# A change to a kernel

A Trainium2 kernel in raw Bass. Each change is traced through the code before it is run; then its result is given, and at the end why.

## The inputs

From the reference program:

~~~python
D_MODEL = 1024
BATCH = 1
SEQ = 128
DEPTH = 2
DEC_BATCH = 1
DEC_SEQ = 256
PAST_LEN = 128
GRID_W = 64
HA = 4
DA = 64
HB = 4
DKB = 64
DVB = 128
RET_CHUNK = 64
HC = 4
DC = 128
NA_ROWS = 8
NA_COLS = 16
N_BRANCH = 3
BRANCH_W = 512
PEER_HEADS = 8
PEER_NKEYS = 128
PEER_DKEY = 256
PEER_TOPK = 16
PEER_N = PEER_NKEYS * PEER_NKEYS
PEER_TOKEN_BLOCK = 128
Q_BLOCK = 128
ROPE_BASE = 10000.0
EPS = 1e-6
IN_WIDTHS = (HA * 2 * DA, HA * 2 * DA, HA * 2 * DA, HB * DKB, HB * DKB, HB * DVB, 2 * HB * DVB,
             HC * DC, HC * DC, HC * DC, N_BRANCH * D_MODEL)
IN_TOTAL = sum(IN_WIDTHS)
kernel_name = "hybrid_diffusion_prefix_trunk"
_drawn_inputs = setup_inputs
def setup_inputs(seed: int = 0) -> dict:
    key = jax.random.key(seed)
    ks = jax.random.split(key, 26)
    f32 = jnp.float32
    nrm = lambda k, s, sc=1.0: jax.random.normal(k, s, f32) * sc
    dec_logit = jnp.log(2.0 ** (5.0 + jnp.arange(HB, dtype=f32)) - 1.0)
    return {
        "x_prompt": nrm(ks[0], (BATCH, SEQ, D_MODEL)),
        "x_sample": nrm(ks[1], (DEC_BATCH, DEC_SEQ, D_MODEL)),
        "c": nrm(ks[2], (DEC_BATCH, D_MODEL)),
        "cache_diff_k": nrm(ks[3], (DEC_BATCH, DEPTH, HA, PAST_LEN, 2 * DA)),
        "cache_diff_v": nrm(ks[4], (DEC_BATCH, DEPTH, HA, PAST_LEN, 2 * DA)),
        "cache_na_k": nrm(ks[5], (DEC_BATCH, DEPTH, HC, PAST_LEN, DC)),
        "cache_na_v": nrm(ks[6], (DEC_BATCH, DEPTH, HC, PAST_LEN, DC)),
        "state_ret": nrm(ks[7], (DEC_BATCH, DEPTH, 2, HB, DKB, DVB)),
        "c_ctx": nrm(ks[8], (D_MODEL,)),
        "w_mod": nrm(ks[9], (DEPTH, D_MODEL, 6 * D_MODEL), 0.5 * D_MODEL ** -0.5),
        "b_mod": nrm(ks[10], (DEPTH, 6 * D_MODEL), 0.01),
        "norm1": 1.0 + nrm(ks[11], (DEPTH, D_MODEL), 0.01),
        "w_in": nrm(ks[12], (DEPTH, D_MODEL, IN_TOTAL), D_MODEL ** -0.5),
        "diff_lambda": nrm(ks[13], (DEPTH, 4, DA), 0.1),
        "diff_gn": 1.0 + nrm(ks[14], (DEPTH, 2 * DA), 0.01),
        "ret_decay": dec_logit + nrm(ks[15], (DEPTH, 2, HB), 0.1),
        "ret_gn": 1.0 + nrm(ks[16], (DEPTH, DVB), 0.01),
        "na_bias": nrm(ks[17], (DEPTH, HC, 2 * NA_ROWS - 1, 2 * NA_COLS - 1), 0.02),
        "w_branch": nrm(ks[18], (DEPTH, N_BRANCH, BRANCH_W, D_MODEL), BRANCH_W ** -0.5),
        "w_out": nrm(ks[19], (DEPTH, D_MODEL, D_MODEL), D_MODEL ** -0.5),
        "norm2": 1.0 + nrm(ks[20], (DEPTH, D_MODEL), 0.01),
        "peer_wq": nrm(ks[21], (DEPTH, D_MODEL, PEER_HEADS * PEER_DKEY), D_MODEL ** -0.5),
        "peer_subkeys": nrm(ks[22], (DEPTH, 2, PEER_NKEYS, PEER_DKEY // 2), (PEER_DKEY // 2) ** -0.5),
        "peer_u": nrm(ks[23], (DEPTH, PEER_N, D_MODEL), D_MODEL ** -0.5),
        "peer_v": nrm(ks[24], (DEPTH, PEER_N, D_MODEL), PEER_HEADS ** -0.5),
        "norm_f": 1.0 + nrm(ks[25], (D_MODEL,), 0.01),
    }
def setup_inputs(seed=0):
    import zlib
    import numpy as np
    out = dict(_drawn_inputs(seed))
    spreads = {}
    factors = {'norm1': 4.727,
     'diff_lambda': 5.85,
     'diff_gn': 8.0,
     'ret_gn': 8.0,
     'na_bias': 58.342,
     'norm2': 34.698,
     'norm_f': 31.112,
     'cache_na_k': 8.0,
     'cache_na_v': 8.0}
    for name, (base, spread) in spreads.items():
        noise = np.random.default_rng([zlib.crc32(name.encode()), seed]).standard_normal(out[name].shape)
        drawn = base * np.exp(spread * noise) if base else spread * noise
        out[name] = jnp.asarray(drawn.astype(out[name].dtype))
    for name, factor in factors.items():
        out[name] = (out[name] * factor).astype(out[name].dtype)
    return out
~~~

## The kernel

This version passes the check below. Parts that the changes do not touch are left out, as marked.

~~~python
from contextlib import ExitStack, contextmanager
import math
import numpy as np
import concourse.bass as bass
from concourse import mybir
F32 = mybir.dt.float32
F32R = mybir.dt.float32r
U32 = mybir.dt.uint32
ALU = mybir.AluOpType
ACT = mybir.ActivationFunctionType
AX_X = mybir.AxisListType.X
P = 128
D = 1024
KD = D // P
DEPTH = 2
NT = 3
TOK = NT * P
LAT = 256
CTX = 128
GRID_W = 64
H = 4
DH = 128
EPS = 1e-6
NEG = -1e30
QA, KA, VA, QB, KB, VB, GB, QC, KC, VC, MG = 0, 512, 1024, 1536, 1792, 2048, 2560, 3584, 4096, 4608, 5120
MIX_W = MG
IN_TOTAL = 8192
NB = 3
BW = 512
PH = 8
NK = 128
TOPK = 16
SLOTS = PH * TOPK
UNIT = 2048
RAW = 4
SPL = 2
C_ID = 0
C_D0 = C_ID + P
C_M0 = C_D0 + 4 * 128
C_IO = C_M0 + 2 * 128
C_NM = C_IO + NK
C_QE = C_NM + 64
C_KE = C_QE + 512
C_COS = C_KE + 2
C_SIN = C_COS + 128
C_LAM = C_SIN + 128
C_ST = C_LAM + 2 * DEPTH
C_DS = C_ST + TOPK
# ... lines 49 to 55 stand in the diff
def constants():
    c = np.zeros((P, C_ALL), np.float32)
    i = np.arange(P)
    c[:, C_ID:C_ID + P] = np.eye(P)
    diff = (i[None, :] - i[:, None]).astype(np.float64)
    c[:, C_D0:C_D0 + 128] = np.maximum(diff, 0)
    c[:, C_D0 + 128:C_D0 + 256] = 128 + diff
    c[:, C_D0 + 256:C_D0 + 384] = np.maximum(-diff, 0)
    c[:, C_D0 + 384:C_D0 + 512] = 128 - diff
    c[:, C_M0:C_M0 + 128] = diff >= 0
    c[:, C_M0 + 128:C_M0 + 256] = diff <= 0
    c[:, C_IO:C_IO + NK] = np.arange(NK)[None, :]
    cq, ck = i % GRID_W, np.arange(GRID_W)
    cs = np.clip(cq - 8, 0, GRID_W - 16)[:, None]
    c[:, C_NM:C_NM + 64] = np.where((ck >= cs) & (ck < cs + 16), 0.0, NEG)
    c[:, C_QE:C_QE + 256] = np.arange(256) + 1
    c[:, C_QE + 256:C_QE + 512] = LAT - np.arange(256)
    c[:, C_KE] = CTX - 1 - i
    c[:, C_KE + 1] = i
    half = 32
    freqs = np.float32(10000.0) ** (-np.arange(0, half, 2, dtype=np.float32) / np.float32(half))
    for t in range(2):
        tok = t * P + i
        for a, pos in enumerate((tok // GRID_W, tok % GRID_W)):
            ang = (pos.astype(np.float32)[:, None] * freqs).astype(np.float32).astype(np.float64)
            o = t * 64 + a * 32
            c[:, C_COS + o:C_COS + o + 16] = c[:, C_COS + o + 16:C_COS + o + 32] = np.cos(ang)
            c[:, C_SIN + o:C_SIN + o + 16] = -np.sin(ang)
            c[:, C_SIN + o + 16:C_SIN + o + 32] = np.sin(ang)
    c[:, C_ST:C_ST + TOPK] = STARTS
    c[:, C_DS:C_DS + TOPK] = np.diff([0] + STARTS)
    c[:, C_EPS] = EPS
    for l in range(DEPTH):
        lam = 0.8 - 0.6 * math.exp(-0.3 * l)
        c[:, C_LAM + 2 * l] = lam
        c[:, C_LAM + 2 * l + 1] = 1.0 - lam
    return c
def sbuf(nc, name, shape, dt=F32):
    return nc.sbuf_tensor(f"{name}_{nc.next_id()}", shape, dt)
def psum(nc, name, shape, dt=F32):
    return nc.psum_tensor(f"{name}_{nc.next_id()}", shape, dt)
class Chain:
    def __init__(self, eng, sem):
        self.eng, self.sem, self.n = eng, sem, 0
    def __call__(self, ins):
        self.n += 1
        ins.then_inc(self.sem, 1)
        self.eng.wait_ge(self.sem, self.n)
@contextmanager
def stage(nc, *names):
    with ExitStack() as ctx:
        sems = [ctx.enter_context(nc.semaphore(f"{n}_{nc.next_id()}")) for n in names]
        yield sems
        for s in sems:
            nc.sync.sem_clear(s)
        nc.all_engine_barrier()
class Buffers:
    pass
def mixed(ap):
    return ap.rearrange("p (i k r) -> p k i r", i=4, k=KD)
def blocks(ap):
    return ap.rearrange("p (k i r) -> p k i r", i=4, k=KD)
def at(l, ap):
    names = " ".join("bcdefg"[:len(ap.shape) - 1])
    first = names.split(" ")[0]
    return ap[bass.ds(l, 1)].rearrange(f"a {names} -> (a {first}) {names[len(first) + 1:]}".strip())
def product(pe, out, ah, al, bh, bl, first, last):
    pe.matmul(out, ah, bh, start=first, stop=False, skip_group_check=True)
# ... lines 124 to 142 left out
                sp.dma_start(cond[KD:16, :], a["c"].rearrange("a (k p) -> (a k) p", p=P)).then_inc(loaded, 16)
                sp.dma_start(b.cst[:, :], a["const"]).then_inc(loaded, 16)
                sp.dma_start(b.x[:, 0, :], a["x_prompt"][0]).then_inc(loaded, 16)
                sp.dma_start(b.x[:, 1:3, :], a["x_sample"][0].rearrange("(t p) d -> p t d", p=P)).then_inc(loaded, 16)
                for l in range(DEPTH):
                    for r in range(4):
                        for h in range(H):
                            rows = a["na_pad"][l, h, 7 - r:11 - r, :]
                            src = bass.AP(tensor=rows.tensor, offset=rows.offset + 63,
                                          ap=[[127, 4], [-1, 64], [1, 64]])
                            dst = b.bias[l, 64 * (r % 2):64 * (r % 2) + 64, r // 2, h, :]
                            sp.dma_start(dst.rearrange("p (j n) -> j p n", j=4), src).then_inc(biases, 16)
                sp.wait_ge(loaded, 5 * 16)
                sp.wait_ge(biases, DEPTH * 4 * H * 16)
            @block.scalar
            def _(act):
                act.wait_ge(loaded, 5 * 16)
                act.activation(cond[:, :], cond[:, :], ACT.Silu).then_inc(silu_done, 1)
            @block.tensor
            def _(pe):
                pe.wait_ge(silu_done, 1)
                pe.transpose(ps[:, 0:16], cond[:, :], b.ident[0:16, 0:16]).then_inc(turned, 1)
            @block.vector
            def _(dve):
                dve.wait_ge(turned, 1)
                dve.tensor_copy(b.cnd[:, :, :], ps[:, 0:16].rearrange("p (c k) -> p k c", c=2)).then_inc(copied, 1)
def load_modulation(sp, b, a, l, chunks, landed, used):
    w = at(l, a["w_mod"]).rearrange("(q k p) n -> q p k n", p=P, k=4)
    for n in range(2 * chunks):
        if n >= RAW:
            sp.wait_ge(used, n - RAW + 1)
        sp.dma_start(b.wraw[:, n % RAW, :].rearrange("p (k n) -> p k n", k=4),
                     w[n % 2][:, :, (n // 2) * 512:(n // 2) * 512 + 512]).then_inc(landed[n % RAW], 16)
def multiply_modulation(pe, b, acc, chunk, landed, used, kept):
    if chunk >= 2:
        pe.wait_ge(kept, chunk - 1)
    for k in range(KD):
        n = 2 * chunk + k // 4
        if k % 4 == 0:
            pe.wait_ge(landed[n % RAW], 16 * (n // RAW + 1))
        last = pe.matmul(acc[0:2, chunk % 2, :], b.cnd[:, k, :], b.wraw[:, n % RAW, (k % 4) * 512:(k % 4) * 512 + 512],
                         start=(k == 0), stop=(k == KD - 1), skip_group_check=True)
        if k % 4 == 3:
            last.then_inc(used, 1)
def keep_modulation(act, rows, acc, chunk, used, kept, written):
    act.wait_ge(used, 2 * chunk + 2)
    if chunk >= 2:
        act.wait_ge(written[chunk % 2], 16 * (chunk // 2))
    act.activation(rows[:, chunk % 2, :], acc[0:2, chunk % 2, :], ACT.Copy).then_inc(kept, 1)
def store_modulation(eng, b, rows, chunk, kept, written):
    eng.wait_ge(kept, chunk + 1)
    eng.dma_start(b.mods[:, chunk * 512:chunk * 512 + 512], rows[:, chunk % 2, :]).then_inc(written[chunk % 2], 16)
def first_modulation(nc, b, a):
    with ExitStack() as ctx:
        rows = ctx.enter_context(sbuf(nc, "mod_rows", [2, 2, 512], F32))
        acc = ctx.enter_context(psum(nc, "mod_acc", [P, 2, 512], F32))
        with stage(nc, *[f"landed{j}" for j in range(RAW)], "used", "kept", "written0", "written1") as (
                *landed, used, kept, written0, written1), nc.Block() as block:
            written = (written0, written1)
            @block.sync
            def _(sp):
                load_modulation(sp, b, a, 0, MOD_CHUNKS, landed, used)
            @block.tensor
            def _(pe):
                for chunk in range(MOD_CHUNKS):
                    multiply_modulation(pe, b, acc, chunk, landed, used, kept)
            @block.scalar
            def _(act):
                for chunk in range(MOD_CHUNKS):
                    keep_modulation(act, rows, acc, chunk, used, kept, written)
                    store_modulation(act, b, rows, chunk, kept, written)
                for w in written:
                    act.wait_ge(w, 16 * MOD_CHUNKS // 2)
def norm(nc, b, a, l, which):
    PARTS = (0, 1, 3, 4)
    MB = len(PARTS) * KD
    with ExitStack() as ctx:
        xn = ctx.enter_context(sbuf(nc, "xn", [P, NT, D], F32))
        h = ctx.enter_context(sbuf(nc, "h", [P, KD, TOK], F32))
        st = ctx.enter_context(sbuf(nc, "norm_stats", [P, 4, NT], F32))
        ps = ctx.enter_context(psum(nc, "ps_norm", [P, NT * 2, 512], F32))
        if which == 0:
            rows = ctx.enter_context(sbuf(nc, "mod_all", [3, 4 * D], F32))
            nrm = ctx.enter_context(sbuf(nc, "norm_rows", [16, P], F32))
            cols = ctx.enter_context(sbuf(nc, "mod_cols", [P, 3 * MB + 16], F32))
            one = ctx.enter_context(sbuf(nc, "one_plus", [P, 2, KD, 2], F32))
            pc = ctx.enter_context(psum(nc, "ps_cols", [P, 512], F32))
        with stage(nc, "squared", "dve_done", "rooted", "scaled", "turned", "h_done", "hi_done", "lo_done",
                   "mods_in", "mods_turned") as (
                squared, dve_done, rooted, scaled, turned, h_done, hi_done, lo_done, mods_in, mods_turned), nc.Block() as block:
            if which == 0:
                @block.sync
                def _(sp):
                    bias = at(l, a["b_mod"]).rearrange("(a n) -> a n", a=1)
                    for row, src in enumerate((b.mods[0:1], b.mods[1:2], bias)):
                        sp.dma_start(rows[row:row + 1, 0:2 * D], src[:, 0:2 * D]).then_inc(mods_in, 16)
                        for part in (3, 4):
                            sp.dma_start(blocks(rows[row:row + 1, (part - 1) * D:part * D]),
                                         mixed(src[:, part * D:part * D + D])).then_inc(mods_in, 16)
                    sp.dma_start(nrm[0:KD, :], at(l, a["norm1"]).rearrange("(k p) -> k p", p=P)).then_inc(mods_in, 16)
                    sp.dma_start(nrm[KD:16, :].rearrange("k (i r) -> k i r", i=4),
                                 at(l, a["norm2"]).rearrange("(i k r) -> k i r", i=4, k=KD)).then_inc(mods_in, 16)
                    sp.wait_ge(mods_in, 11 * 16)
            @block.scalar
            def _(act):
                for t in range(NT):
                    act.activation(xn[:, t, :], b.x[:, t, :], ACT.Square,
                                   accum_out=st[:, 0, t:t + 1]).then_inc(squared, 1)
                act.wait_ge(dve_done, 1)
                act.activation(st[:, 2, :], st[:, 1, :], ACT.Sqrt).then_inc(rooted, 1)
                for t in range(NT):
                    act.wait_ge(h_done, t + 1)
                    act.activation(b.hhi[:, :, t * P:t * P + P], h[:, :, t * P:t * P + P],
                                   ACT.Copy).then_inc(hi_done, 1)
            @block.vector
            def _(dve):
                link = Chain(dve, dve_done)
                dve.wait_ge(squared, NT)
                link(dve.tensor_scalar(st[:, 1, :], st[:, 0, :], 1.0 / D, EPS, ALU.mult, ALU.add))
                dve.wait_ge(rooted, 1)
                link(dve.reciprocal(st[:, 3, :], st[:, 2, :]))
                for t in range(NT):
                    dst, src = (blocks(xn[:, t, :]), mixed(b.x[:, t, :])) if which else (xn[:, t, :], b.x[:, t, :])
                    dve.tensor_scalar(dst, src, st[:, 3, t:t + 1], None, ALU.mult).then_inc(scaled, 1)
                if which == 0:
                    dve.wait_ge(mods_turned, 1)
                    link(dve.tensor_copy(cols[:, :], pc[:, 0:3 * MB + 16]))
                    m = cols[:, 0:3 * MB].rearrange("p (g k c) -> p g k c", g=4, k=KD)
                    for s in range(2):
                        last = dve.tensor_tensor(b.shift[:, s], m[:, 2 * s, :, 0:2],
                                                 m[:, 2 * s, :, 2:3].to_broadcast([P, KD, 2]), ALU.add)
                        last = dve.tensor_tensor(one[:, s], m[:, 2 * s + 1, :, 0:2],
                                                 m[:, 2 * s + 1, :, 2:3].to_broadcast([P, KD, 2]), ALU.add)
                    link(last)
                    link(dve.tensor_scalar(one[:, :, :, :], one[:, :, :, :], 1.0, None, ALU.add))
                    for s in range(2):
                        last = dve.tensor_tensor(
                            b.scale[:, s], one[:, s],
                            cols[:, 3 * MB + KD * s:3 * MB + KD * s + KD].unsqueeze(2).to_broadcast([P, KD, 2]),
                            ALU.mult)
                    link(last)
                for t in range(NT):
                    dve.wait_ge(turned, t + 1)
# ... lines 286 to 309 left out
def project(nc, b, a, l):
    N = MIX_W // 512
    w = at(l, a["w_in"]).rearrange("(q k p) n -> q p k n", p=P, k=4)
    with ExitStack() as ctx:
        acc = ctx.enter_context(psum(nc, "proj_acc", [P, 2 * NT, 512], F32))
        with stage(nc, *[f"landed{j}" for j in range(RAW)], "high", "split", "multiplied", "stored",
# ... lines 316 to 320 left out
            def _(sp):
                def load(it, j):
                    sp.dma_start(b.wraw[:, j, :].rearrange("p (k n) -> p k n", k=4),
                                 w[j % 2][:, :, bass.ds(it * 1024 + (j // 2) * 512, 512)]).then_inc(landed[j], 16)
                for j in range(4):
                    load(0, j)
# ... lines 327 to 331 left out
                with sp.Fori(1, N // 2) as it:
                    for j in range(4):
                        sp.wait_ge(split, it * 4 + (j + 1))
                        load(it, j)
# ... lines 336 to 418 left out
def attention(nc, b, a, l):
# ... lines 420 to 426 left out
    with ExitStack() as ctx:
# ... lines 428 to 457 left out
        with stage(nc, "diff_loaded", "na_loaded", "written", "turned", "turns_copied", "scored_d", "scored_n",
# ... lines 459 to 461 left out
                diff_loaded, na_loaded, written, turned, turns_copied, scored_d, scored_n, dve_done, shifted_d,
# ... lines 463 to 469 left out
            def _(sp):
                for i, (ck, cv, loaded) in enumerate((("cache_diff_k", "cache_diff_v", diff_loaded),
# ... lines 472 to 481 left out
                for out, col in (("o_diff_k", KA), ("o_diff_v", VA), ("o_na_k", KC), ("o_na_v", VC)):
                    sp.dma_start(at(l, a[out][0]).rearrange("h s d -> s h d"),
                                 b.proj[:, 0, col:col + 512].rearrange("p (h d) -> p h d", h=H)).then_inc(written, 16)
                sp.wait_ge(written, 64)
# ... lines 486 to 627 left out
            def _(pe):
# ... lines 629 to 672 left out
                def values(u, kind):
# ... lines 674 to 679 left out
                    for i, vi in enumerate(v):
# ... lines 681 to 700 left out
def retention(nc, b, a, l):
    PR = H // 2
    with ExitStack() as ctx:
# ... lines 704 to 722 left out
        with stage(nc, "loaded", "written", "turned", "turns_copied", "scored", "dve_done", "mats", "ends",
                   "masked", "s_decayed", "o_done", "o_copied", "k_scaled", "states", "s_out", "edges", "q_ready",
                   "squared", "rooted", "silu_done", "gate_ready") as (
                loaded, written, turned, turns_copied, scored, dve_done, mats, ends, masked, s_decayed, o_done,
# ... lines 727 to 729 left out
            def _(sp):
# ... lines 731 to 735 left out
                for d in range(2):
                    sp.dma_start(at(l, a["o_state"][0])[d].rearrange("h k v -> k h v"), so[:, d, :, :])\
                        .then_inc(written, 16)
                sp.wait_ge(written, 32)
# ... lines 740 to 849 left out
            def _(pe):
# ... lines 851 to 864 left out
                def add(h):
# ... lines 866 to 875 left out
                    for (d, t), blks in terms.items():
                        out = po[:, d, t * P:t * P + P]
                        for i, (blk, vt) in enumerate(blks):
# ... lines 879 to 1058 left out
def key_scores(nc, b, a, l):
    w = at(l, a["peer_wq"]).rearrange("(i k r) n -> i r k n", i=4, k=KD)
    G = 2 * PH
    with ExitStack() as ctx:
# ... lines 1063 to 1071 left out
        with stage(nc, *[f"landed{j}" for j in range(RAW)], "keys_in", "k_turned", "k_copied",
# ... lines 1073 to 1111 left out
            def _(dve):
                link = Chain(dve, dve_done)
                for g in range(G):
                    s = [pss[:, g % 2, t * P:t * P + P] for t in range(NT)]
                    v, ix = b.best[:, :, g, :], b.index[:, :, g, :]
# ... lines 1117 to 1146 left out
                    pe.wait_ge(k_copied, 1)
                    if g >= 2:
                        pe.wait_ge(picked, g - 1)
                    for t in range(NT):
                        r = slice(t * P, t * P + P)
                        last = pe.matmul(pss[:, g % 2, r], q[:, g % 2, r], skt[:, g % 2, :], start=True, stop=True,
                                         skip_group_check=True)
                    last.then_inc(scored, 1)
                pe.wait_ge(keys_in, 16)
                for i in range(2):
                    last = pe.transpose(tp[:, i * P:i * P + P], sk[:, i, :], b.ident)
                last.then_inc(k_turned, 1)
                query(0)
                for g in range(1, G):
                    query(g)
                    score(g - 1)
                score(G - 1)
def choose(nc, b, a, nl):
    HH = NT * PH
    CHUNKS = MOD_CHUNKS - MOD_BESIDE
    wide = [P, SLOTS, TOPK]
    with ExitStack() as ctx:
        sb = lambda n, s, dt=F32: ctx.enter_context(sbuf(nc, n, s, dt))
        ixf = sb("key_index_f", [P, HH, 2, TOPK])
        d1 = sb("index_steps", [P, HH, TOPK])
        cand = sb("sums", [P, HH, NSUM])
        best = sb("best_sums", [P, HH, TOPK])
        pos = sb("best_pos", [P, HH, TOPK], U32)
        posf = sb("best_pos_f", [P, HH, TOPK])
        off = sb("best_column", [P, NT, SLOTS])
        code = sb("code", [P, NT, 2, SLOTS], U32)
        codef = sb("code_f", [P, NT, 3, SLOTS])
        ge = sb("row_reached", [P, SLOTS, TOPK])
        eq = sb("column_equal", [P, 2, SLOTS, TOPK])
        out = sb("slots", [P, NT, 3, SLOTS])
        e = sb("exps", [P, HH, TOPK])
        st = sb("gate_stats", [P, 2, HH])
        rows = sb("mod_rows", [2, 2, 512])
        acc = ctx.enter_context(psum(nc, "mod_acc", [P, 2, 512], F32))
        pt = ctx.enter_context(psum(nc, "ps_slots", [P, NT, 512], F32))
        with stage(nc, *[f"landed{j}" for j in range(RAW)], "used", "kept", "written0", "written1", "dve_done", "ask",
                   "expd", "compared", "picked", "ready", "turned", "slots_in") as (
                *landed, used, kept, written0, written1, dve_done, ask, expd, compared, picked, ready, turned,
                slots_in), nc.Block() as block:
            written = (written0, written1)
            @block.sync
            def _(sp):
                load_modulation(sp, b, a, nl, CHUNKS, landed, used)
            @block.tensor
            def _(pe):
                for chunk in range(CHUNKS):
                    multiply_modulation(pe, b, acc, chunk, landed, used, kept)
                for t in range(NT):
                    pe.wait_ge(ready, t + 1)
                    for i in range(3):
                        last = pe.transpose(pt[:, t, i * P:i * P + P], out[:, t, i, :], b.ident)
                    last.then_inc(turned, 1)
            @block.scalar
            def _(act):
                for chunk in range(CHUNKS):
                    keep_modulation(act, rows, acc, chunk, used, kept, written)
                    store_modulation(act, b, rows, chunk, kept, written)
                    if chunk == 3:
                        act.wait_ge(ask, 1)
                        act.activation(e[:, :, :], e[:, :, :], ACT.Exp).then_inc(expd, 1)
                for t in range(NT):
                    act.wait_ge(turned, t + 1)
                    r = slice(t * P, t * P + P)
                    src = pt[:, t, 0:3 * P].rearrange("p (i n) -> p i n", i=3)
                    act.activation(b.slots[:, 0:3, r], src, ACT.Copy).then_inc(slots_in, 1)
                    act.activation(b.slots[:, 3:5, r], src[:, 0:2], ACT.Copy, scale=-1.0).then_inc(slots_in, 1)
                for w in written:
                    act.wait_ge(w, 16 * CHUNKS // 2)
            @block.gpsimd
            def _(pool):
                for t in range(NT):
                    pool.wait_ge(compared, t + 1)
                    by_head = eq[:, t % 2].rearrange("p (h k) j -> p h k j", h=PH)
                    pool.tensor_tensor(by_head, by_head, ixf[:, PH * t:PH * t + PH, 1, :].unsqueeze(2)
                                       .to_broadcast([P, PH, TOPK, TOPK]), ALU.mult).then_inc(picked, 1)
            @block.vector
            def _(dve):
                link = Chain(dve, dve_done)
                v = b.best[:, :, :, :].rearrange("p t (h s) n -> p (t h) s n", s=2)
                v1, v2 = v[:, :, 0, :], v[:, :, 1, :]
                for i in range(5):
                    n = ROWS[i]
                    last = dve.tensor_tensor(cand[:, :, STARTS[i]:STARTS[i] + n],
                                             v1[:, :, i:i + 1].to_broadcast([P, HH, n]), v2[:, :, 0:n], ALU.add)
                last = dve.tensor_tensor(cand[:, :, STARTS[5]:STARTS[8]].rearrange("p h (i j) -> p h i j", j=2),
                                         v1[:, :, 5:8].unsqueeze(3).to_broadcast([P, HH, 3, 2]),
                                         v2[:, :, 0:2].unsqueeze(2).to_broadcast([P, HH, 3, 2]), ALU.add)
                last = dve.tensor_tensor(cand[:, :, STARTS[8]:NSUM], v1[:, :, 8:16],
                                         v2[:, :, 0:1].to_broadcast([P, HH, 8]), ALU.add)
                link(last)
                for r in range(2):
                    o = slice(8 * r, 8 * r + 8)
                    for h in range(HH):
                        last = dve.max(best[:, h, o], cand[:, h, :])
                    link(last)
                    for h in range(HH):
                        last = dve.max_index(pos[:, h, o], best[:, h, o], cand[:, h, :])
                    link(last)
                    if r == 0:
                        for h in range(HH):
                            last = dve.match_replace(cand[:, h, :], best[:, h, o], cand[:, h, :], -3.0e38)
                        link(last)
                dve.tensor_tensor(e[:, :, :], best[:, :, :], best[:, :, 0:1].to_broadcast([P, HH, TOPK]),
                                  ALU.subtract).then_inc(ask, 1)
                dve.tensor_copy(ixf[:, :, :, :], b.index[:, :, :, :].rearrange("p t (h s) n -> p (t h) s n", s=2))
                link(dve.tensor_copy(posf[:, :, :], pos[:, :, :]))
                dve.tensor_copy(d1[:, :, 0:1], ixf[:, :, 0, 0:1])
                link(dve.tensor_tensor(d1[:, :, 1:TOPK], ixf[:, :, 0, 1:TOPK], ixf[:, :, 0, 0:TOPK - 1], ALU.subtract))
                link(dve.scalar_tensor_tensor(d1[:, :, :], d1[:, :, :], 64.0,
                                              b.cst[:, C_DS:C_DS + TOPK].unsqueeze(1).to_broadcast([P, HH, TOPK]),
                                              ALU.mult, ALU.add))
                def second_index(t):
                    dve.wait_ge(picked, t + 1)
                    dve.tensor_reduce(out[:, t, 2, :], eq[:, t % 2], AX_X, ALU.add).then_inc(ready, 1)
                for t in range(NT):
                    hs = slice(PH * t, PH * t + PH)
                    place = posf[:, hs, :].rearrange("p h k -> p (h k)")
                    link(dve.tensor_tensor(ge[:, :, :], place.unsqueeze(2).to_broadcast(wide),
                                           b.cst[:, C_ST:C_ST + TOPK].unsqueeze(1).to_broadcast(wide), ALU.is_ge))
                    by_head = ge[:, :, :].rearrange("p (h k) j -> p h k j", h=PH)
                    link(dve.tensor_tensor(by_head, by_head, d1[:, hs, :].unsqueeze(2)
                                           .to_broadcast([P, PH, TOPK, TOPK]), ALU.mult))
                    link(dve.tensor_reduce(codef[:, t, 0, :], ge[:, :, :], AX_X, ALU.add))
                    link(dve.tensor_copy(code[:, t, 0, :], codef[:, t, 0, :]))
                    link(dve.tensor_scalar(code[:, t, 1, :], code[:, t, 0, :], 63, None, ALU.bitwise_and))
                    link(dve.tensor_copy(codef[:, t, 1, :], code[:, t, 1, :]))
                    dve.tensor_tensor(off[:, t, :], place, codef[:, t, 1, :], ALU.subtract)
                    link(dve.tensor_tensor(codef[:, t, 2, :], codef[:, t, 0, :], codef[:, t, 1, :], ALU.subtract))
                    link(dve.tensor_scalar(out[:, t, 1, :], codef[:, t, 2, :], 1.0 / 64, None, ALU.mult))
                    dve.tensor_tensor(eq[:, t % 2], off[:, t, :].unsqueeze(2).to_broadcast(wide),
                                      b.cst[:, C_IO:C_IO + TOPK].unsqueeze(1).to_broadcast(wide), ALU.is_equal)\
                        .then_inc(compared, 1)
                    if t == 0:
                        dve.wait_ge(expd, 1)
                        link(dve.tensor_reduce(st[:, 0, :], e[:, :, :], AX_X, ALU.add))
                        link(dve.reciprocal(st[:, 1, :], st[:, 0, :]))
                        link(dve.tensor_tensor(out[:, :, 0, :].rearrange("p t (h k) -> p t h k", h=PH),
                                               e[:, :, :].rearrange("p (t h) k -> p t h k", t=NT),
                                               st[:, 1, :].rearrange("p (t h) -> p t h", t=NT).unsqueeze(3)
                                               .to_broadcast([P, NT, PH, TOPK]), ALU.mult))
                    else:
                        second_index(t - 1)
                second_index(NT - 1)
def spread_gates(nc, b, a, nl, gates_out):
    GROUP = 4
    TG = P // GROUP
    NG = NT * TG
    OH2, OH1 = 3, 2
# ... lines 1300 to 1306 stand in the diff
        gm = sb("gates_tile", [P, 2, NK, P])
        away = sb("distance", [P, GROUP, NK])
        oh2 = sb("one_hot_2", [P, OH2, GROUP, NK])
        oh1 = sb("one_hot_1", [P, OH1, GROUP, NK])
        oha = sb("one_hot_1_act", [P, 2, GROUP, NK])
        w = sb("mod_weights", [P, 512])
        rows = sb("mod_row", [2, 512])
        acc = ctx.enter_context(psum(nc, "mod_acc", [P, 512], F32))
        ps = ctx.enter_context(psum(nc, "ps_gates", [P, 6, 512], F32))
        wm = at(nl, a["w_mod"]).rearrange("(k p) n -> p k n", p=P)
        with stage(nc, "landed", "used", "kept", "mods_out", "hot1", "hot1_act", "hot2", "spread", "summed",
                   "stored") as (landed, used, kept, mods_out, hot1, hot1_act, hot2, spread, summed,
                                 stored), nc.Block() as block:
            @block.sync
            def _(sp):
                def load(m):
                    if m:
                        sp.wait_ge(used, m)
# ... lines 1325 to 1332 stand in the diff
                        sp.dma_start(dst[:, 32 * q:32 * q + 32, :], gm[:, t % 2, 32 * q:32 * q + 32, :])\
                            .then_inc(gates_out[q], 16)
            @block.tensor
            def _(pe):
                def modulate(m):
                    pe.wait_ge(landed, 16 * (m + 1))
                    if m % KD == 0 and m:
                        pe.wait_ge(kept, m // KD)
                    pe.matmul(acc[0:2, :], b.cnd[:, m % KD, :], w[:, :], start=(m % KD == 0), stop=(m % KD == KD - 1),
                              skip_group_check=True).then_inc(used, 1)
                for g in range(NG):
                    pe.wait_ge(hot2, g + 1)
                    if by_act(g):
                        pe.wait_ge(hot1_act, (g + 1) // SHARE)
                        first = oha[:, (g // SHARE) % 2]
                    else:
                        pe.wait_ge(hot1, own(g) + 1)
                        first = oh1[:, own(g) % OH1]
                    if g >= 6:
                        pe.wait_ge(stored, g - 5)
                    for i in range(GROUP):
# ... lines 1354 to 1361 stand in the diff
                def hot(g):
                    j = g // SHARE
                    if j >= 2:
                        act.wait_ge(summed, g - 2 * SHARE + 1)
                    if j:
                        act.wait_ge(hot1_act, j)
                    for i in range(GROUP):
                        n = g * GROUP + i
                        last = act.activation(away[:, i, :], iota, ACT.Abs, bias=b.slots[:, 4, n:n + 1])
                    last.then_inc(spread, 1)
                    act.wait_ge(spread, j + 1)
                    for i in range(GROUP):
                        n = g * GROUP + i
                        last = act.activation(oha[:, j % 2, i, :], away[:, i, :], ACT.Relu,
                                              bias=b.slots[:, 0, n:n + 1], scale=b.slots[:, 3, n:n + 1])
                    last.then_inc(hot1_act, 1)
                def store(g):
                    t = g // TG
                    n = (g % TG) * GROUP
                    act.wait_ge(summed, g + 1)
                    if t >= 2 and g % TG == 0:
                        for q in range(4):
                            act.wait_ge(gates_out[q], 16 * (t - 1))
                    act.activation(gm[:, t % 2, :, n:n + GROUP].rearrange("p i n -> p n i"),
                                   ps[:, g % 6, :].rearrange("p (n i) -> p n i", n=GROUP), ACT.Copy)\
                        .then_inc(stored, 1)
                def keep(chunk):
                    act.wait_ge(used, KD * (chunk + 1))
                    if chunk:
                        act.wait_ge(mods_out, 16 * chunk)
                    act.activation(rows[:, :], acc[0:2, :], ACT.Copy).then_inc(kept, 1)
                    act.wait_ge(kept, chunk + 1)
                    c = (first_chunk + chunk) * 512
                    act.dma_start(b.mods[:, c:c + 512], rows[:, :]).then_inc(mods_out, 16)
                hot(SHARE - 1)
                for g in range(NG):
# ... lines 1398 to 1405 stand in the diff
                iota = b.cst[:, C_IO:C_IO + NK]
                for g in range(NG):
                    if g >= OH2:
                        dve.wait_ge(summed, g - OH2 + 1)
                    n = g * GROUP
                    dve.tensor_tensor(oh2[:, g % OH2], iota.unsqueeze(1).to_broadcast([P, GROUP, NK]),
                                      b.slots[:, 2, n:n + GROUP].unsqueeze(2).to_broadcast([P, GROUP, NK]),
                                      ALU.is_equal).then_inc(hot2, 1)
                    if not by_act(g):
                        if own(g) >= OH1:
                            before = next(x for x in range(g) if own(x) == own(g) - OH1 and not by_act(x))
                            dve.wait_ge(summed, before + 1)
                        for i in range(GROUP):
                            last = dve.tensor_scalar(oh1[:, own(g) % OH1, i, :], iota, b.slots[:, 1, n + i:n + i + 1],
                                                     b.slots[:, 0, n + i:n + i + 1], ALU.is_equal, ALU.mult)
                        last.then_inc(hot1, 1)
def experts(nc, b, a, l, gates_out):
    E = NK
    GATES_OUT = 16 * NT
    ut = at(l, a["peer_u"]).rearrange("(m c e) (i n) -> e i c m n", e=E, i=4, m=4)
    vt = at(l, a["peer_v"]).rearrange("(p i) d -> i p d", i=E)
    gt = b.gates.rearrange("t i p n -> i p t n")
    with ExitStack() as ctx:
        sb = lambda n, s, dt=F32: ctx.enter_context(sbuf(nc, n, s, dt))
        ps = lambda n, s: ctx.enter_context(psum(nc, n, s, F32))
        u, v = sb("u_rows", [P, 2, D]), sb("v_rows", [P, 2, D])
        g = sb("gate_block", [P, 2, NT, P])
        gx = sb("gated_out", [P, NT, D])
        sb("quarters_going_out", [P, 5 * TOK + NK * P - (4 * D + 2 * TOK + NT * D)])
        u_t = sb("u_turned", [P, 2, KD * P])
        uhi, ulo = sb("u_hi", [P, 2, KD * P], F32R), sb("u_lo", [P, 2, KD * P], F32R)
        vhi, vlo = sb("v_hi", [P, 2, D], F32R), sb("v_lo", [P, 2, D], F32R)
        act_out = sb("gelu_out", [P, 2, TOK])
        wt = sb("weights", [P, 2, TOK])
        whi, wlo = sb("w_hi", [P, 2, TOK], F32R), sb("w_lo", [P, 2, TOK], F32R)
        acc = ps("expert_acc", [P, NT * 2, 512])
        pa = ps("ps_act", [P, 512])
        with stage(nc, "u_in0", "u_in1", "v_in0", "v_in1", "g_in0", "g_in1", "u_turned", "u_high", "u_low",
                   "scored", "gelu_done", "weighed", "w_high", "w_low", "v_high", "v_low", "summed", "gated",
                   "added") as (
                u_in0, u_in1, v_in0, v_in1, g_in0, g_in1, u_turned, u_high, u_low, scored, gelu_done, weighed,
                w_high, w_low, v_high, v_low, summed, gated, added), nc.Block() as block:
            u_in, v_in, g_in = (u_in0, u_in1), (v_in0, v_in1), (g_in0, g_in1)
            def load(eng, e, par, first):
                if not first:
                    eng.wait_ge(u_turned, e - 1)
                src = ut[bass.ds(e, 1)].rearrange("a i c m n -> (a i) c m n")
                for i in range(4):
                    eng.dma_start(u[32 * i:32 * i + 32, par, :].rearrange("p (m n) -> p m n", m=4), src[i])\
                        .then_inc(u_in[par], 16)
                if not first:
                    eng.wait_ge(v_low, e - 1)
                eng.dma_start(v[:, par, :], vt[bass.ds(e, 1)].rearrange("a p d -> (a p) d")).then_inc(v_in[par], 16)
            @block.sync
            def _(sp):
                with sp.Fori(1, E // 2) as pair:
                    e = pair * 2
                    load(sp, e, 0, False)
                    load(sp, e + 1, 1, False)
            def landed_count(e, par, per):
                return (e // 2 + 1) * per if isinstance(e, int) else (e - par) * (per // 2) + per
            @block.scalar
            def _(act):
                def u_part(e, par, first):
                    act.wait_ge(u_turned, e + 1)
                    if not first:
                        act.wait_ge(scored, e - 1)
# ... lines 1473 to 1494 left out
                for par in range(2):
                    load(act, par, par, True)
# ... lines 1497 to 1580 left out
def final(nc, b, a):
    with ExitStack() as ctx:
# ... lines 1583 to 1585 left out
        with stage(nc, "loaded", "squared", "dve_done", "rooted", "normed", "written") as (
                loaded, squared, dve_done, rooted, normed, written), nc.Block() as block:
            @block.sync
            def _(sp):
                sp.dma_start(gf[:, :], a["norm_f"].partition_broadcast(P)).then_inc(loaded, 16)
                sp.wait_ge(normed, NT)
                sp.dma_start(a["o_prompt"][0], y[:, 0, :]).then_inc(written, 16)
                sp.dma_start(a["o_sample"][0].rearrange("(t p) d -> p t d", p=P), y[:, 1:3, :]).then_inc(written, 16)
                sp.wait_ge(written, 32)
# ... lines 1595 to 1612 left out
def program(nc, a):
    with ExitStack() as ctx:
# ... lines 1615 to 1636 left out
        with nc.Fori(0, DEPTH) as l:
# ... lines 1638 to 1649 left out
            with stage(nc, "gates_out0", "gates_out1", "gates_out2", "gates_out3") as gates_out:
                with sbuf(nc, "slots_t", [P, 5, TOK]) as b.slots:
                    with sbuf(nc, "best_keys", [P, NT, 2 * PH, TOPK]) as b.best, \
                            sbuf(nc, "key_index", [P, NT, 2 * PH, TOPK], U32) as b.index:
# ... lines 1654 to 1683 left out
~~~

## The check

Each version is built for the chip and then run in the instruction-level simulator with its race detector on. The run must end, and the outputs must be finite and agree with the reference within bounds. A version can fail by a data race, a semaphore race, a deadlock, NaN or inf, wrong values, a read of memory that it has not written, or a refusal by the build. The simulator fills memory that was never written with NaN and refuses most reads of bytes that still belong to an earlier tile.

## Change 1, to the kernel above

~~~diff
--- before.py
+++ after.py
@@ -49,7 +49,7 @@
 C_EPS = C_DS + TOPK
 C_ALL = C_EPS + 1
 MOD_CHUNKS = 6 * D // 512
-MOD_BESIDE = 4
+MOD_BESIDE = 3
 ROWS = [TOPK // (i + 1) for i in range(TOPK)]
 STARTS = [sum(ROWS[:i]) for i in range(TOPK)]
 NSUM = sum(ROWS)
@@ -1300,7 +1300,8 @@
     SHARE = 4
     by_act = lambda g: g % SHARE == SHARE - 1
     own = lambda g: g - (g + 1) // SHARE
-    BLOCKS = MOD_BESIDE * KD
+    beside = [0, 3, 6, 8, 11, 13, 16, 18, 21, 24, 27, 30] + [TG * t + g for t in (1, 2) for g in range(15, 32, 3)]
+    assert len(beside) == MOD_BESIDE * KD
     first_chunk = MOD_CHUNKS - MOD_BESIDE
     with ExitStack() as ctx:
         sb = lambda n, s, dt=F32: ctx.enter_context(sbuf(nc, n, s, dt))
@@ -1325,8 +1326,9 @@
                     c = (first_chunk + m // KD) * 512
                     sp.dma_start(w[:, :], wm[:, m % KD, c:c + 512]).then_inc(landed, 16)
                 for t in range(NT):
-                    for m in range(BLOCKS * t // NT, BLOCKS * (t + 1) // NT):
-                        load(m)
+                    for m, g in enumerate(beside):
+                        if g // TG == t:
+                            load(m)
                     sp.wait_ge(stored, TG * (t + 1))
                     dst = b.gates[t].rearrange("i p n -> p i n")
                     for q in range(4):
@@ -1354,8 +1356,8 @@
                         last = pe.matmul(ps[:, g % 6, i * NK:i * NK + NK], first[:, i, :], oh2[:, g % OH2, i, :],
                                          start=True, stop=True, skip_group_check=True)
                     last.then_inc(summed, 1)
-                    if g % 3 == 1:
-                        modulate(g // 3)
+                    if g in beside:
+                        modulate(beside.index(g))
             @block.scalar
             def _(act):
                 iota = b.cst[:, C_IO:C_IO + NK]
@@ -1398,8 +1400,8 @@
                     store(g)
                     if g % SHARE == 0 and g + 2 * SHARE - 1 < NG:
                         hot(g + 2 * SHARE - 1)
-                    if g % (3 * KD) == 3 * KD - 1:
-                        keep(g // (3 * KD))
+                    if g in beside[KD - 1::KD]:
+                        keep(beside.index(g) // KD)
                 act.wait_ge(mods_out, 16 * MOD_BESIDE)
             @block.vector
             def _(dve):
~~~

### Trace

1. The diff, hunk by hunk.
 - `MOD_BESIDE = 4` becomes 3. It feeds `CHUNKS` in `choose`, and in `spread_gates` it feeds `first_chunk`, the assert and `act.wait_ge(mods_out, 16 * MOD_BESIDE)`.
 - `BLOCKS` becomes a list `beside` of group numbers, with an assert on its length.
 - The sync engine's `load(m)` calls (buffer `w`, semaphores `landed` and `used`) are picked by the list.
 - The tensor engine's `modulate` calls (PSUM `acc`, semaphores `landed`, `used`, `kept`) follow `g in beside`.
 - The scalar engine's `keep` calls (`rows`, `b.mods`, semaphores `used`, `kept`, `mods_out`) follow `beside[KD - 1::KD]`.

2. The constants. `MOD_CHUNKS = 6 * D // 512` = 12. `CHUNKS = MOD_CHUNKS - MOD_BESIDE` was 8 and is now 9, and `first_chunk` is 9. `choose` writes column chunks 0 to 8 of `b.mods` and `spread_gates` writes 9 to 11, so all 12 are covered once. The count in `choose` is now odd, so each use of it needs a check.

3. The list. The first literal has 12 entries, 0 to 30, all below TG = 32. `range(15, 32, 3)` is 15, 18, 21, 24, 27, 30, giving 47 to 62 for t = 1 and 79 to 94 for t = 2. In total 12 + 6 + 6 = 24 = 3 * 8, so the assert holds. TG is defined above the list, and the lambda-free expression uses only TG, which exists by then.

4. Do loads and multiplies agree in `spread_gates`? `load(m)` does `sp.wait_ge(used, m)`, and the wait in `modulate` is `pe.wait_ge(landed, 16 * (m + 1))`. With one load in flight at a time, the counts match: load 0 brings 16, multiply 0 at g = 0 brings `used` to 1, load 1 follows. Load 11 needs `used` 11, reached at g = 27, and multiply 11 runs at g = 30. The sync engine then waits for `stored` 32. Load 12 comes after that, needs `used` 12, and serves g = 47. The scalar engine can store groups 0 to 31 without load 12, so no cycle arises there. For t = 2, load 18 follows `stored` 64 and serves g = 79, by the same reasoning.

5. Does `keep` sit where its data can be ready? `beside[7::8]` is [18, 56, 94]: index 7 is 18, index 15 is 47 + 3*3 = 56, index 23 is 94. `keep(0)` after `store(18)` waits for `used` 8, which multiply 7 at g = 18 gives. Multiply 8 at g = 21 waits `kept` 1. Between 18 and 21 the tensor engine needs no store beyond `stored` g - 5 and one-hots. `by_act(19)` needs `hot1_act` 5, that is `hot(19)`, issued at g = 12 on the scalar queue, before `keep(0)`. So `keep(0)` does not block what it waits for. For chunk 1, `keep(1)` waits `used` 16, from multiply 15 at g = 56, and multiply 16 at g = 59 waits `kept` 2. The last, `keep(2)`, needs `used` 24, from g = 94. Three writes bring `mods_out` to 48 = 16 * 3, which the final wait asks. Nothing here hangs.

6. Does `acc` in `spread_gates` get overwritten too early? Multiplies 8 and 16 have `start` and wait on `kept` 1 and 2, incremented by the copy that reads `acc`. `rows` is guarded by `act.wait_ge(mods_out, 16 * chunk)`. That closes it.

7. Now `choose` with CHUNKS = 9. `load_modulation` makes 18 loads, n = 0 to 17. For n = 17, `used` must be 14, and two increments per chunk give 18 in all. `landed[0]` and `landed[1]` receive five loads (80) and the others four (64). The last multiply, chunk 8, uses n = 16 and 17, waiting 16 * 5 = 80 on slots 0 and 1. That is met.

8. The copies. `keep_modulation` for chunk 8 waits `used` 18, then `written[0]` at 16 * 4 = 64, from chunks 0, 2, 4, 6. Chunk 7 waits `written[1]` at 16 * 3 = 48, from chunks 1, 3, 5. These are met. `kept` reaches 9, and chunk 8's multiply waits `kept` 7. Met.

9. The closing wait of the scalar queue in `choose`: `for w in written: act.wait_ge(w, 16 * CHUNKS // 2)`. The expression is (16 * 9) // 2 = 72 for both semaphores. `store_modulation` increments `written[chunk % 2]` by 16. `written0` takes chunks 0, 2, 4, 6, 8: 80. `written1` takes chunks 1, 3, 5, 7: 64. With 8 chunks both had 64 and the wait was 64.

10. Can the wait on `written0` for 72 pass? The total is 80, so it passes, though 72 is not a multiple of 16. The Trainium skill's DMA page says that only the full count means all data has landed, so 72 could on the chip pass with chunk 8's write partly outstanding. It does end, however.

11. Can the wait on `written1` for 72 pass? The semaphores are entered fresh by `stage` and cleared at its end, and only `store_modulation` in this block adds to them. Four DMAs give at most 64. No later chunk exists to add 16, as the loop is `for chunk in range(CHUNKS)`. So the scalar engine stands at that wait for ever. `stage` ends with `nc.all_engine_barrier()`, so the other engines cannot go on without it.

12. Is the wait reached on every schedule? Everything ahead on the scalar queue (steps 7 and 8, the `Exp`, and the copies from `pt`) gets its increments: `ask` comes from the vector engine, which depends on nothing of chunk 8; `turned` comes after the tensor engine's ninth chunk. `first_modulation` uses `MOD_CHUNKS` = 12, where 96 on each semaphore matches six writes, so it is unaffected. The call sites of `choose` are left out; the function has no condition around the wait.

13. Weighing. The reworked interleaving in `spread_gates` is consistent. The certain fault lies outside the edited lines: an odd CHUNKS makes the two `written` totals 80 and 64, while both are waited at 72. The unfinished-DMA looseness on `written0` is only possible and would come just before, but the wait on `written1` can never be met. The forecast is a hang in `choose`.

Verdict before the run: it deadlocks (chance of passing: 3 in 100).

### Result

The version failed with a semaphore race.

~~~text
SemaphoreRace: Activation (I-5697) waits for semaphore $240 written0_5408 >= 72, which can be met part-way through Activation (I-5686) (incremented it to 80): on hardware the wait may pass before all of it has landed.
~~~

## Trying a fix

Step 10 found this fault: `written0` awaited at 72, incremented to 80 by chunk 8's write. Step 11's unreachable 72 on `written1` shares the line. With `CHUNKS` 9, the repair must await each semaphore's own total, 80 and 64; `first_modulation` keeps six writes on each.

~~~diff
--- before.py
+++ after.py
@@ -1216,6 +1216,6 @@
                     act.activation(b.slots[:, 0:3, r], src, ACT.Copy).then_inc(slots_in, 1)
                     act.activation(b.slots[:, 3:5, r], src[:, 0:2], ACT.Copy, scale=-1.0).then_inc(slots_in, 1)
-                for w in written:
-                    act.wait_ge(w, 16 * CHUNKS // 2)
+                for j, w in enumerate(written):
+                    act.wait_ge(w, 16 * ((CHUNKS - j + 1) // 2))
             @block.gpsimd
             def _(pool):
~~~

For `j` 0 the wait becomes 16 * 5 = 80 and for `j` 1 it becomes 16 * 4 = 64, the exact totals that `store_modulation` adds. Neither can pass part-way and both can be met. No buffer is added. The remaining risk is a fault in `spread_gates` that the early stop hid, but its counts of `used`, `landed`, `kept` and `mods_out` balance, and each reload of `w` waits for the multiply before it. Chance of passing: 92 in 100.

The patched version passed the check.

The run confirms that waits at 80 and 64 pass the check, in the simulator and not on a chip. The patch cures the fault: each target is its semaphore's own total, so the extra order is only what the last store needs. The change keeps `MOD_BESIDE = 3` and its new interleaving whole. `first_modulation` has the halved form too, right while `MOD_CHUNKS` is even.

## Why change 1 failed

The Trainium skill's DMA page gives the rule: a DMA's engines finish independently, and only the full count means that all data has landed. With `CHUNKS` 8 the old line asked 64 of both semaphores, four whole DMAs each, which protected the earlier kernel. A chip would meet both faults: the first wait may pass before chunk 8's columns are in `b.mods`, and by the counts the second wait never ends, so the scalar engine would stand there.

The trace in hindsight. The place was found but the faults were ranked wrongly. Step 10 states that 72 "could on the chip pass with chunk 8's write partly outstanding", then lets it go with "It does end, however." Step 13 calls it "only possible" and puts the certain hang first, though it also says that it "would come just before". That left out that the check counts a semaphore race as a failure in itself, and a target of 72 among steps of 16 is visible in the arithmetic. The loop `for w in written` takes `written0` first, so the race is reported before the wait on `written1` is reached.

Step 11's count, 64 against 72, is right, but no run shows that hang. Step 5 is right too: group 19 needs `hot(19)`, issued after `store(12)`, which the code confirms.

To carry over. When a change leaves a chunk count that does not divide evenly over alternating DMA semaphores, recompute every wait that splits it. A target that falls inside a 16-step which its semaphore does take is a race, unless another wait already orders the whole step before it; a target above the semaphore's total is a hang. Here the race stood first on the queue.
